# A change to a kernel

A Trainium2 kernel in raw Bass. Each change is traced through the code before it is run; then its result is given, and at the end why.

## The inputs

From the reference program:

~~~python
D_MODEL = 1024
BATCH = 1
SEQ = 512
DEPTH = 2
CHUNK = 64
Q_BLOCK = 128
EPS = 1e-6
NEG_INF = -1e30
MLA_HEADS = 8
QK_NOPE = 64
QK_ROPE = 32
V_HEAD = 64
Q_LORA = 256
KV_LORA = 128
ROPE_THETA = 10000.0
MLA_WIDTH = MLA_HEADS * V_HEAD
POOL_WINDOWS = (2, 4, 8, 16)
POOL_GROUPS = 4
POOL_GROUP_DIM = 64
POOL_WIDTH = POOL_GROUPS * POOL_GROUP_DIM
POOL_MAX_WIN = 16
SGU_BLOCK = 128
SGU_GROUPS = 4
SGU_GROUP_DIM = 64
SGU_WIDTH = SGU_GROUPS * SGU_GROUP_DIM
CONV_K = 3
CONV_WIDTH = 256
N_BRANCH = 4
D_FF = ((8 * D_MODEL + 3 * 256 - 1) // (3 * 256)) * 256
IN_SIZES = (Q_LORA, KV_LORA, QK_ROPE, POOL_WIDTH, SGU_WIDTH, SGU_WIDTH,
            CONV_WIDTH, CONV_WIDTH, CONV_WIDTH, N_BRANCH * D_MODEL)
IN_WIDTH = sum(IN_SIZES)
N_A = DEPTH // 2
N_B = DEPTH - N_A
LEFT_CHUNKS = 8
BAND = (LEFT_CHUNKS + 1) * CHUNK
PAD = LEFT_CHUNKS * CHUNK
D_RNN = D_MODEL
LRU_BLOCKS = 8
LRU_BW = D_RNN // LRU_BLOCKS
CONV_W = 4
LRU_C = 8.0
N_HEADS = 16
HEAD_DIM = D_MODEL // N_HEADS
def setup_inputs(seed=0):
    out = dict(first_inputs(seed))
    for name, value in second_inputs(seed + 1).items():
        if name != "x":
            out[name + "_2"] = value
    return out
def setup_inputs(seed=0):
    import zlib
    import numpy as np
    out = dict(_drawn_inputs(seed))
    spreads = {}
    factors = {'g_cq': 6.738,
     'g_ckv': 4.102,
     'a_norm_2': 4.298,
     'a_conv_b_2': 3.94,
     'a_b_gate_2': 8.0,
     'kv_norm_2': 8.0,
     'k_norm_2': 8.0,
     'b_norm_2': 8.0,
     'b_q_norm_2': 8.0,
     'b_rel_bias_2': 8.0}
    for name, (base, spread) in spreads.items():
        noise = np.random.default_rng([zlib.crc32(name.encode()), seed]).standard_normal(out[name].shape)
        drawn = base * np.exp(spread * noise) if base else spread * noise
        out[name] = __import__('jax').numpy.asarray(drawn.astype(out[name].dtype))
    for name, factor in factors.items():
        out[name] = (out[name] * factor).astype(out[name].dtype)
    return out
~~~

## The kernel

This version passes the check below. Parts that the changes do not touch are left out, as marked.

~~~python
import concourse.bass as bass
from concourse import mybir
from contextlib import ExitStack
F32 = mybir.dt.float32
F32R = mybir.dt.float32r
ALU = mybir.AluOpType
ACT = mybir.ActivationFunctionType
AX = mybir.AxisListType
P = 128
S = 512
D = 1024
DT = D // P
SCORE_AT = ((1, 384), (2, 0), (1, 0), (0, 0))
PROBS = 10 * P
V_BANK = ((4, 5, 0, 1), (2, 3, 6, 7))
POOL_BANK = (4, 7, 7, 4)
# ... lines 17 to 22 stand in the diff
H1, NOPE, ROPE, VH = 8, 64, 32, 64
QK = NOPE + ROPE
FT = 22
CHUNKS = (8, 8, 6)
U_IN, U_SLOTS, U_YA, U_OUT = 18, 6 * H1 - 1, DT // 2, DT
U_FFN = 2 * FT + DT * len(CHUNKS)
U_LAYER = U_IN + U_SLOTS + U_YA + U_OUT + U_FFN
QK0, UV1 = 14, 17
S_OUTS, S_PARTS = tuple(8 * h + h // 2 for h in range(H1)), tuple(2 * h + h // 2 for h in range(H1))
# ... lines 32 to 37 stand in the diff
U_SECOND = U_AIN + U_AGATE + U_AOUT + U_MLP + U_K + U_V + U_Q + U_O + U_MLP
NU = L1 * U_LAYER + U_SECOND
B2 = L1 * U_LAYER
_names = []
for _l in range(L1):
# ... lines 43 to 46 left out
VCOL, NV = {}, 0
# ... lines 48 to 61 left out
SPLIT, SRC, _at, _src = {}, {}, 0, 0
# ... lines 63 to 67 left out
    SPLIT[_n], SRC[_n] = _at, _src
    _at += _t
    _src += _t * _v
XDONE = {"post_mix0": 0, "post_ffn0": 8, "post_mix1": 16, "post_ffn1": 24, "a_out": 32, "mlp0": 40, "b_out": 48, "mlp1": 56}
def build(nc, xT, w_all, vecs, cossin, win_fix, pool_w, sgu_wT, sgu_b, sgu_g, bias2, outT):
    base = (nc.sbuf_base + 31) // 32 * 32
    place = [base]
    def at(name, shape, dt, offset):
        return nc.alloc_sbuf_tensor_at(name, shape, dt, offset=offset)
# ... lines 77 to 81 left out
    KB = 1024
    X = at("X", [P, DT, S], F32, room(16 * KB))
    w_hi = at("w_hi", [P, WSLOTS, UNIT], F32R, room(WSLOTS * 4 * KB))
    ow = room(WSLOTS * 4 * KB)
    w_raw = at("w_raw", [P, WSLOTS, UNIT], F32, ow)
    w_lo = at("w_lo", [P, WSLOTS, UNIT], F32R, ow)
    oh = room(32 * KB)
    H_hi = at("H_hi", [P, DT, S], F32R, oh)
    H_lo = at("H_lo", [P, DT, S], F32R, oh + 16 * KB)
    probs2 = at("probs2", [P, 4, PROBS], F32, oh)
    probsT2 = at("probsT2", [P, 2, 3 * S], F32, oh + 4 * (3 * PROBS + 1280))
    o1 = room(32 * KB)
# ... lines 94 to 102 left out
    oy = room(40 * KB)
    Y_hi = at("Y_hi", [P, 10, S], F32R, oy)
    Y_lo = at("Y_lo", [P, 10, S], F32R, oy + 20 * KB)
# ... lines 106 to 109 left out
    o3 = room(30 * KB)
# ... lines 111 to 123 left out
    Dn = at("Dn", [P, DT, S], F32, o3)
    recp = at("recp", [P, DT, 520], F32, o3)
    lru_t = at("lru_t", [P, DT, S], F32, o3)
    lru_u = at("lru_u", [P, 4, S], F32, o3 + 18 * KB)
    fa = at("fa", [P, 2, S], F32, o3 + 16 * KB)
# ... lines 129 to 134 stand in the diff
    RS = at("RS", [P, S], F32, room(2 * KB))
    og = room(6 * KB)
    ACC = at("ACC", [P, S], F32, og)
    SQ = at("SQ", [P, 2, S], F32, og + 2 * KB)
    G = at("G", [P, 3, S], F32, og)
    XS = at("XS", [P, 2, S], F32, room(4 * KB))
    V = at("V", [P, NV], F32, room(NV * 4))
# ... lines 142 to 156 left out
    with ctx:
        ps = ctx.enter_context(nc.psum_tensor("ps", [P, 8, S], F32))
        def sem(n):
            return ctx.enter_context(nc.semaphore(n))
        w_loaded = [sem(f"w_loaded{i}") for i in range(WSLOTS)]
        w_hi_ready, w_lo_ready, w_used, unit_out = sem("w_hi_ready"), sem("w_lo_ready"), sem("w_used"), sem("unit_out")
        w_lo_half = sem("w_lo_half")
# ... lines 164 to 167 left out
        x_done = sem("x_done")
# ... lines 169 to 172 left out
        src_ready = sem("src_ready")
        hi_ready = sem("hi_ready")
        lo_ready = sem("lo_ready")
        chain = sem("chain")
        a_chain = sem("a_chain")
        part_mm, out_free = sem("part_mm"), sem("out_free")
        br_mm, br_act, br_vec = sem("br_mm"), sem("br_act"), sem("br_vec")
        s_ready, max_ready, exp_done, s_free = sem("s_ready"), sem("max_ready"), sem("exp_done"), sem("s_free")
        p_ready, t_done, pt_a, pt_v, pv_done = sem("p_ready"), sem("t_done"), sem("pt_a"), sem("pt_v"), sem("pv_done")
        sig_done = sem("sig_done")
        merged, merged_hi, merged_lo = sem("merged"), sem("merged_hi"), sem("merged_lo")
        f_lin, f_act = sem("f_lin"), sem("f_act")
        lru_act, lru_vec = sem("lru_act"), sem("lru_vec")
        lru_mm, lru_sig, lru_tanh, lru_exp = sem("lru_mm"), sem("lru_sig"), sem("lru_tanh"), sem("lru_exp")
        rec_tap, lru_sq = sem("rec_tap"), sem("lru_sq")
        lru_sum, lru_root, gelu_done = sem("lru_sum"), sem("lru_root"), sem("gelu_done")
        eps_ready = sem("eps_ready")
        post_inv, post_turned = sem("post_inv"), sem("post_turned")
        hn_sq, hn_mm, hn_mean, hn_root, hn_inv, hn_row, hn_turned, hn_done = (
            sem("hn_sq"), sem("hn_mm"), sem("hn_mean"), sem("hn_root"), sem("hn_inv"), sem("hn_row"), sem("hn_turned"), sem("hn_done"))
        inv_wide = sem("inv_wide")
# ... lines 194 to 199 stand in the diff
            return ap.bitcast(F32)
        def score(j, lo, hi):
            bank, c = SCORE_AT[j]
            return ps[:, bank, c + lo:c + hi]
# ... lines 204 to 242 left out
        def bank(o):
# ... lines 244 to 246 left out
        UAO = B2 + DT + U_AGATE + DT
# ... lines 248 to 252 left out
        UM0 = UAO + U_AOUT
        UK = UM0 + U_MLP
        UVV = UK + U_K
# ... lines 256 to 261 stand in the diff
            eng.dma_start(V[:], vecs).then_inc(consts_loaded, 16)
            eng.dma_start(w_raw[:, 0, :], w_all[0]).then_inc(w_loaded[0], 16)
            for k in range(DT):
                eng.dma_start(X[:, k, :], xT[k * P:(k + 1) * P, :]).then_inc(x_loaded[k], 16)
            for s in range(1, WSLOTS):
                eng.dma_start(w_raw[:, s, :], w_all[s]).then_inc(w_loaded[s], 16)
            eng.dma_start(CS[:], cossin).then_inc(tables_loaded, 16)
            eng.dma_start(winfix[:], win_fix).then_inc(tables_loaded, 16)
            with eng.Fori(1, NU // WSLOTS) as i:
                for s in range(WSLOTS):
                    eng.wait_ge(w_used, i * WSLOTS + (s - WSLOTS + 1))
                    eng.dma_start(w_raw[:, s, :], w_all[bass.ds(i * WSLOTS + s, 1)].rearrange("o p n -> (o p) n")).then_inc(w_loaded[s], 16)
            for k in range(DT):
                eng.wait_ge(x_done, XDONE["mlp1"] + k + 1)
# ... lines 276 to 278 left out
        def _(eng):
# ... lines 280 to 297 left out
            def low(u, s):
                eng.wait_ge(w_hi_ready, u + 1)
                nc.gpsimd.tensor_tensor(w_lo[:, s, 0:UNIT // 2], w_raw[:, s, 0:UNIT // 2], f(w_hi[:, s, 0:UNIT // 2]),
                                        ALU.subtract).then_inc(w_lo_half, 1)
                nc.gpsimd.tensor_tensor(w_lo[:, s, UNIT // 2:UNIT], w_raw[:, s, UNIT // 2:UNIT], f(w_hi[:, s, UNIT // 2:UNIT]),
                                        ALU.subtract).then_inc(w_lo_ready, 1)
            def lows(a, b):
                first, last = -(-a // WSLOTS), b // WSLOTS
                for u in range(a, first * WSLOTS):
                    low(u, u % WSLOTS)
                with eng.Fori(first, last) as i:
                    for s in range(WSLOTS):
                        low(i * WSLOTS + s, s)
                for u in range(last * WSLOTS, b):
                    low(u, u % WSLOTS)
            def pooled(name):
                n, b, pb, t, on_pe = NORMS[name]
                eng.wait_ge(std_ready, n)
                for k in range(t - 1):
                    eng.wait_ge(sqp_ready, pb + k + 1)
                    if k == 0:
                        i = nc.gpsimd.tensor_copy(ACC[:], SQ[:, k % 2, :])
                    else:
                        eng.wait_ge(sq_pooled, pb + k)
                        i = nc.gpsimd.tensor_tensor(ACC[:], ACC[:], SQ[:, k % 2, :], ALU.add)
# ... lines 323 to 334 stand in the diff
                eng.wait_ge(inv_ready, h + 1)
                if h >= 2:
                    eng.wait_ge(t_done, 2 * H1 + h - 1)
# ... lines 338 to 341 left out
            for h in range(H2):
                if h + 2 < H2:
                    widened(h + 2)
                eng.wait_ge(hi_ready, SPLIT["att2"] + h + 1)
# ... lines 346 to 354 stand in the diff
                if isinstance(u, int) and u >= NU:
                    return
                act.wait_ge(w_loaded[c % WSLOTS], (u - (c % WSLOTS)) * (16 // WSLOTS) + 16)
                nc.scalar.activation(w_hi[:, c % WSLOTS, :], w_raw[:, c % WSLOTS, :], ACT.Copy).then_inc(w_hi_ready, 1)
            def tick(u, c=None):
                split_weights(u + AHEAD, (u if c is None else c) + AHEAD)
            def norm_tile(name, src, ready, k, split, dst):
# ... lines 362 to 366 left out
                if on_pe:
                    nc.scalar.activation(dst(k), src(k), ACT.Copy, scale=v(name, k)).then_inc(hi_ready, 1)
# ... lines 369 to 377 left out
            def norm(name, src, ready, d, split=None, dst=None, meanwhile=None, by_token=False, after=None):
                n, b, pb, t, on_pe = NORMS[name]
                for k in range(t):
                    norm_tile(name, src, ready, k, split, dst)
                    if after:
                        after(k)
                norm_root(name, d, meanwhile, by_token)
# ... lines 385 to 395 left out
            def x_tile(name, done):
                return lambda k: norm_tile(name, lambda k: X[:, k, :], (x_done, XDONE[done]), k, True, H_dst)
            def tick_and_split(u0, tile):
                for k in range(DT):
                    tick(u0 + k)
                    if k:
                        tile(k - 1)
# ... lines 403 to 443 left out
            def slot(l, h):
# ... lines 445 to 454 left out
                for j in range(4):
                    w = P * (j + 1)
                    i = nc.scalar.activation(probs[:, off:off + w], score(j, 0, w), ACT.Exp, bias=st[:, g % 2, j:j + 1],
                                             scale=QK ** -0.5, accum_out=st[:, g % 2, 4 + j:5 + j])
# ... lines 459 to 484 left out
            for l in range(L1):
# ... lines 486 to 521 left out
                for t in range(2):
                    for q in range(2):
                        r = slice(64 * q, 64 * q + 64)
                        i = nc.scalar.activation(Y_hi[r, 4 + t, :], ps[r, POOL_BANK[2 * t + q], :], ACT.Copy,
                                                 scale=V[r, VCOL[f"pool_scale{l}"] + t:VCOL[f"pool_scale{l}"] + t + 1])
# ... lines 527 to 673 left out
            lru_hi(1)
            gelu(6)
            tick(UAO)
            lru_hi(2)
# ... lines 678 to 708 stand in the diff
            tick(UK)
            norm_root("kv_norm", D, by_token=True)
            def head_raw(i, u, b, dst, scale):
                act.wait_ge(w_used, u + 1)
                if i >= 2:
                    act.wait_ge(hn_mm, i - 1)
                nc.scalar.activation(SQ[:, i % 2, :], ps[:, b, :], ACT.Square)
                nc.scalar.activation(dst, ps[:, b, :], ACT.Copy, scale=scale).then_inc(hn_sq, 1)
# ... lines 717 to 741 left out
            for k in (6, 7):
                nc.scalar.activation(H_hi[:, k, :], X[:, k, :], ACT.Copy, scale=v("b_norm", k)).then_inc(hi_ready, 1)
# ... lines 744 to 753 left out
            attention(2 * H1, H2)
            for k in range(DT):
                if k >= 2:
# ... lines 757 to 770 stand in the diff
                    pe.wait_ge(unit_out, free)
                s = c % WSLOTS
                for k in range(tiles):
                    if squares:
                        squares(k)
                    if ready is not None:
                        pe.wait_ge(made, ready + (step * (k + 1)))
                    if by_half and k == tiles // 2:
                        pe.wait_ge(w_lo_ready, u + 1)
                    m = three(out, w_hi[:, s, k * P:(k + 1) * P], w_lo[:, s, k * P:(k + 1) * P], xh(k), xl(k), k == 0, k == tiles - 1)
                m.then_inc(w_used, 1)
# ... lines 782 to 791 left out
            def in_pairs(u0, xh, xl, made, ready):
# ... lines 793 to 795 left out
                for k in range(DT):
                    pe.wait_ge(made, ready + k + 1)
                    first = product(u0, k, xh, xl)
                    second = product(u0 + 1, k, xh, xl)
# ... lines 800 to 826 left out
            def join_late(u0, n, xh, xl, ready, wide=5, late=1):
                last = u0 + n - 1
# ... lines 829 to 847 left out
            Hh, Hl = (lambda k: H_hi[:, k, :]), (lambda k: H_lo[:, k, :])
            Yh, Yl = (lambda k: Y_hi[:, k, :]), (lambda k: Y_lo[:, k, :])
# ... lines 850 to 862 left out
            def norm(name):
                n, b, pb, t, on_pe = NORMS[name]
                pe.wait_ge(sq_added, b + t)
                if n:
                    pe.wait_ge(std_ready, n)
                MM(ps[:, 7, :], ones[:], ACC[:], start=True, stop=True).then_inc(ssum_ready, 1)
# ... lines 869 to 1111 left out
            def gates(q):
# ... lines 1113 to 1124 left out
                m.then_inc(w_used if q % 2 else lru_mm, 1)
# ... lines 1126 to 1131 left out
            gates(2)
            gelu_unit(1)
            gates(3)
            for n in range(2, DT):
# ... lines 1136 to 1154 stand in the diff
                if i:
                    pe.wait_ge(hn_mean, i)
                else:
                    pe.wait_ge(eps_ready, 1)
                for j in range(4):
                    m = MM(ps[:, 7, 2 * j:2 * j + 2], SQ[:, i % 2, j * P:(j + 1) * P], ones64[:, 0:P:HD2], start=True, stop=True)
                m.then_inc(hn_mm, 1)
            def head_turn(i):
# ... lines 1163 to 1165 left out
                for j in range(4):
                    m = nc.tensor.transpose(ps[:, 6, j * P:(j + 1) * P], XS[:, 0, j * P:(j + 1) * P], ident[:])
                m.then_inc(hn_turned, 1)
            def between(i, at=4):
                def one(k):
                    if k == at:
                        if i % 8 >= 2:
                            head_turn(i - 2)
# ... lines 1174 to 1180 stand in the diff
            for j in range(4):
                m = MM(ps[:, 7, j:j + 1], ACC[:, j * P:(j + 1) * P], ones[:, 0:1], start=True, stop=True)
            m.then_inc(ssum_ready, 1)
# ... lines 1184 to 1187 left out
            for half in range(2):
                for q in range(4):
                    u = UVV + 4 * half + q
                    pe.wait_ge(w_lo_ready, u + 1)
# ... lines 1192 to 1196 left out
                    for k in range(2):
                        wh, wl = w_hi[:, u % 4, k * S:(k + 1) * S], w_lo[:, u % 4, k * S:(k + 1) * S]
# ... lines 1199 to 1204 left out
                        for i in range(4):
                            t = slice(i * P, (i + 1) * P)
                            first, last = q == 0 and k == 0, q == 3 and k == 1
# ... lines 1208 to 1229 left out
            o_tile(7).then_inc(w_used, 1)
            gemm(UO + 1, DT - 1, Yh, Yl)
            mlp(1, UM1)
        @block.vector
        def _(dve):
            VE = nc.vector
            links = [0]
            def link(ins):
# ... lines 1238 to 1254 stand in the diff
                n, b, pb, t, on_pe = NORMS[name]
                dve.wait_ge(sq_ready, b + k + 1)
                if k == 0:
                    i = VE.tensor_copy(ACC[:], SQ[:, (b + k) % 2, :])
                else:
                    i = VE.tensor_tensor(ACC[:], ACC[:], SQ[:, (b + k) % 2, :], ALU.add)
# ... lines 1261 to 1266 left out
            def lo_gain(split, k, src, gain, hi, lo):
                dve.wait_ge(hi_ready, SPLIT[split] + k + 1)
# ... lines 1269 to 1425 left out
            def attended(l):
                def low(m):
                    dve.wait_ge(merged_hi, l * DT + m + 1)
                    VE.tensor_tensor(M_lo[:, m, :], XS[:, m % 2, :], f(M_hi[:, m, :]), ALU.subtract).then_inc(merged_lo, 1)
                    dve.wait_ge(merged_lo, l * DT + m + 1)
# ... lines 1431 to 1449 left out
            for l in range(L1):
# ... lines 1451 to 1546 left out
                def ffn(size, u0, i, off, lk, last=False):
# ... lines 1548 to 1550 left out
                    for j in range(size):
# ... lines 1552 to 1560 left out
                        k0 = SPLIT[f"ffn{l}"] + off + j + 1
# ... lines 1562 to 1686 left out
                product(n)
            lru_lo(7)
            def add_to_x(u, k, name):
                dve.wait_ge(w_used, u + 1)
# ... lines 1691 to 1724 stand in the diff
            mlp(0, UM0)
            dve.wait_ge(std_ready, NORMS["kv_norm"][0] + 1)
            e2 = hn[:, 3, :].rearrange("p (j n) -> p j n", n=2)
            for q in range(2):
                i = VE.tensor_scalar(e2[:, :, q:q + 1], ps[:, 7, 0:4].rearrange("p (j n) -> p j n", n=1), EPS / D, EPS * EPS, ALU.mult, ALU.add)
# ... lines 1730 to 1734 left out
            def head_mean(i):
                dve.wait_ge(hn_mm, i + 1)
                VE.scalar_tensor_tensor(hn[:, 0, :], ps[:, 7, 0:8], 1.0 / HD2, hn[:, 3, :], ALU.mult, ALU.add).then_inc(hn_mean, 1)
# ... lines 1738 to 1795 left out
            maxima(2)
            attention(H2)
            for k in range(8):
# ... lines 1799 to 1804 stand in the diff
    def blocks(w, rows, cols):
        return [w[r * P:(r + 1) * P][:, c] for r, c in zip(rows, cols)]
    def cols(c):
        return slice(c, c + P)
    K8 = range(DT)
    units = []
    def unit(parts):
        u = np.zeros((P, UNIT), np.float32)
        at = 0
        for b in parts:
            u[:, at:at + b.shape[1]] = b
            at += b.shape[1]
        units.append(u)
    def column(w, c, rows=K8):
        return [w[r * P:(r + 1) * P][:, c] for r in rows]
# ... lines 1820 to 1853 left out
    for m in range(8, 16):
        unit(column(w, cols(m * P)))
    for m in range(8):
        if m in (0, 2):
            unit([inp["a_w_gate_2"][0, n] for n in range(2 * m, 2 * m + 4)])
        unit(column(w, cols(m * P)))
# ... lines 1860 to 1870 stand in the diff
    for half in range(2):
        for q in range(4):
            unit(column(inp["w_kv_2"], slice(D + half * S, D + (half + 1) * S), range(2 * q, 2 * q + 2)))
    for m in range(DT):
        unit(column(inp["b_w_q_2"][0], cols(m * P)))
# ... lines 1876 to 1923 left out
~~~

## The check

Each version is built for the chip and then run in the instruction-level simulator with its race detector on. The run must end, and the outputs must be finite and agree with the reference within bounds. A version can fail by a data race, a semaphore race, a deadlock, NaN or inf, wrong values, a read of memory that it has not written, or a refusal by the build. The simulator fills memory that was never written with NaN and refuses most reads of bytes that still belong to an earlier tile.

## Change 1, to the kernel above

~~~diff
--- before.py
+++ after.py
@@ -17,6 +17,10 @@
 EPS = 1e-6
 NEG = -1e30
 UNIT = 8 * P
+HS = S // 2
+S1_, S2_, S4_, S3_ = range(4)
+COPY_G, COPY_R1, COPY_V, COPY_R2 = range(4)
+BANK_Q, BANK_G, BANK_V, BANK_R = 4, 5, 6, 7
 WSLOTS = 4
 AHEAD = 2
 L1 = 2
@@ -32,6 +36,8 @@
 N_OUT1, N_PART = 2 + 4 + S_OUTS[-1] + 7 + DT, 1 + S_PARTS[-1] + 2 + U_YA
 H2, HD2 = 16, 64
 QUARTERS = 4
+STAGES = 2 * QUARTERS
+PAIRS = 2 * (STAGES - 1)
 U_AIN, U_AGATE, U_AOUT = 16, 2, DT
 U_MLP = QUARTERS * 2 * DT
 U_K, U_V, U_Q, U_O = DT, 8, DT, DT
@@ -129,6 +135,14 @@
     fb = at("fb", [P, 2, S], F32, o3 + 20 * KB)
     V2 = at("V2", [P, 4, D], F32, o3)
     rel_bias = at("rel_bias", [P, H2, 2 * P], F32, o3 + 16 * KB)
+    T_hi = at("T_hi", [P, 4, 4, HS], F32R, o1)
+    T_raw = at("T_raw", [P, 4, 4, HS], F32, o1 + 16 * KB)
+    T_lo = at("T_lo", [P, 4, 4, HS], F32R, o1 + 16 * KB)
+    E_hi = at("E_hi", [P, 2, 4, S], F32R, o3)
+    E_at = (o3 + 24 * KB, oy + 16 * KB, oy + 36 * KB)
+    E_raw = (at("E_raw0", [P, 4, S], F32, E_at[0]), at("E_raw1", [P, 2, S], F32, E_at[1]), at("E_raw2", [P, 2, S], F32, E_at[2]))
+    E_lo = (at("E_lo0", [P, 4, S], F32R, E_at[0]), at("E_lo1", [P, 2, S], F32R, E_at[1]), at("E_lo2", [P, 2, S], F32R, E_at[2]))
+    cp = at("cp", [P, 4, HS], F32, o3 + 32 * KB)
     o_rs2 = room(2 * KB)
     RS2 = at("RS2", [P, S], F32, o_rs2)
     spread_inv = at("spread_inv", [P, 2, 2 * P], F32, o_rs2)
@@ -194,6 +208,10 @@
         inv_ready, scaled_done = sem("inv_ready"), sem("scaled_done")
         bias_loaded = sem("bias_loaded")
         stored = sem("stored")
+        t_raw, t_sum, t_hi, t_lo_v, t_lo_g = sem("t_raw"), sem("t_sum"), sem("t_hi"), sem("t_lo_v"), sem("t_lo_g")
+        st_sum, st_hi, st_lo = sem("st_sum"), sem("st_hi"), sem("st_lo")
+        st_mm, st_copy, st_c, st_lin = sem("st_mm"), sem("st_copy"), sem("st_c"), sem("st_lin")
+        d_mm, d_out = sem("d_mm"), sem("d_out")
         def v(name, k=0, n=1):
             return V[:, VCOL[name] + k:VCOL[name] + k + n]
         def f(ap):
@@ -256,6 +274,22 @@
         UQ = UVV + U_V
         UO = UQ + U_Q
         UM1 = UO + U_O
+        def pair_at(n, i, w):
+            return i * 4 + (PAIRS * n + w)
+        def pair_unit(U0, i, w, j=0):
+            return i * 16 + (U0 + 4 + 4 * w + j)
+        def loads(u, c):
+            return w_loaded[c % WSLOTS], (u - (c % WSLOTS)) * (16 // WSLOTS) + 16
+        def sums_of(t, w, o, n=1):
+            if w % 2 == 0:
+                return t[0][:, o:o + n, :]
+            return t[1 + o // 2][:, o % 2:o % 2 + n, :]
+        def up_tile(w, j):
+            return 4 * ((1 + w // 2) % 2) + 2 * (w % 2) + j
+        def down_tile(w, j):
+            return 4 * ((w // 2) % 2) + j
+        def down_half(n, i, w, d):
+            return i * 8 + ((2 * PAIRS + 4) * n + 2 * w + d // 2 + 1)
         block = ctx.enter_context(nc.Block())
         @block.sync
         def _(eng):
@@ -323,12 +357,48 @@
                     i.then_inc(sq_pooled, 1)
                 eng.wait_ge(sq_pooled, pb + t - 1)
                 eng.sem_inc(sq_pooled, 1)
+            def low_pair(n, U0, i, w):
+                u, q, c = pair_unit(U0, i, w), pair_at(n, i, w), U0 + 4 + 4 * w
+                s2, s1 = c % WSLOTS, (c + 1) % WSLOTS
+                eng.wait_ge(w_hi_ready, u + 2)
+                eng.wait_ge(st_sum, q * 4 + 3)
+                nc.gpsimd.tensor_tensor(w_lo[:, s1, S:UNIT], w_raw[:, s1, S:UNIT], f(w_hi[:, s1, S:UNIT]), ALU.subtract).then_inc(w_lo_half, 1)
+                eng.wait_ge(st_sum, q * 4 + 4)
+                nc.gpsimd.tensor_tensor(w_lo[:, s2, S:UNIT], w_raw[:, s2, S:UNIT], f(w_hi[:, s2, S:UNIT]), ALU.subtract).then_inc(w_lo_half, 1)
+                nc.gpsimd.tensor_tensor(w_lo[:, s1, 0:S], w_raw[:, s1, 0:S], f(w_hi[:, s1, 0:S]), ALU.subtract).then_inc(w_lo_ready, 1)
+                for m, o in enumerate((S1_, S2_, S4_, S3_)):
+                    if m < 3:
+                        eng.wait_ge(st_hi, q * 3 + (m + 1))
+                    nc.gpsimd.tensor_tensor(sums_of(E_lo, w, o), sums_of(E_raw, w, o), f(E_hi[:, w % 2, o:o + 1, :]),
+                                            ALU.subtract).then_inc(st_lo if m else w_lo_ready, 1)
+            def low_mlp(n, U0):
+                def low_tokens(t):
+                    eng.wait_ge(t_hi, 4 * n + t + 2)
+                    nc.gpsimd.tensor_tensor(T_lo[:, t, :, :], T_raw[:, t, :, :], f(T_hi[:, t, :, :]), ALU.subtract).then_inc(t_lo_g, 1)
+                def window(i, w):
+                    low_pair(n, U0, i, w)
+                    if isinstance(i, int) and i == 0 and w == 0:
+                        low_tokens(2)
+                    for j in (2, 3):
+                        low(pair_unit(U0, i, w, j), (U0 + j) % WSLOTS)
+                low_tokens(1)
+                for w in range(4):
+                    window(0, w)
+                with eng.Fori(1, QUARTERS - 1) as i:
+                    for w in range(4):
+                        window(i, w)
+                for w in range(2):
+                    window(QUARTERS - 1, w)
+                for u in range(U0 + 60, U0 + U_MLP):
+                    low(u, u % WSLOTS)
             at = 0
             for name, u0 in DOUBLE:
                 lows(at, u0 + 4)
                 pooled(name)
                 at = u0 + 4
-            lows(at, UO)
+            lows(at, UM0 + 4)
+            low_mlp(0, UM0)
+            lows(UK, UO)
             low(UO, 0)
             low(UO + 1, 1)
             def widened(h):
@@ -346,9 +416,8 @@
                 nc.gpsimd.tensor_tensor(of_tiles(Y_lo, h // 2, h), scaled2(h), f(of_tiles(Y_hi, h // 2, h)), ALU.subtract).then_inc(lo_ready, 1)
                 if h in (4, 7):
                     low(UO + 2 + (h > 4), 2 + (h > 4))
-            with eng.Fori(UO // WSLOTS + 1, NU // WSLOTS) as i:
-                for s in range(WSLOTS):
-                    low(i * WSLOTS + s, s)
+            lows(UO + 4, UM1 + 4)
+            low_mlp(1, UM1)
         @block.scalar
         def _(act):
             def split_weights(u, c):
@@ -678,31 +747,99 @@
             gelu(7)
             for k in range(3, DT):
                 lru_hi(k)
+            def tokens_split(n, k):
+                nc.scalar.activation(T_raw[:, 0:3:2, k, :], X[:, k, :].rearrange("p (h c) -> p h c", c=HS), ACT.Copy,
+                                     scale=v(f"mlp{n}", k)).then_inc(t_raw, 1)
             for k in range(1, DT):
                 tick(UAO + k)
                 x_tile("mlp0", "a_out")(k - 1)
+                if k <= 4:
+                    tokens_split(0, k - 1)
             def mlp(n, U0):
                 x_tile(f"mlp{n}", "b_out" if n else "a_out")(DT - 1)
                 tick(U0)
                 norm_root(f"mlp{n}", D)
-                def quarter(i, first, last):
-                    for j in range(8):
-                        u = i * 16 + (U0 + j)
-                        if j or not first:
-                            tick(u, U0 + j)
+                def hi_second(i, w):
+                    u, c = pair_unit(U0, i, w), U0
+                    act.wait_ge(*loads(u, c))
+                    nc.scalar.activation(w_hi[:, c % WSLOTS, S:UNIT], w_raw[:, c % WSLOTS, S:UNIT], ACT.Copy).then_inc(w_hi_ready, 1)
+                def hi_unit(i, w, j):
+                    split_weights(pair_unit(U0, i, w, j), U0 + j)
+                def hi_sum(i, w, o, m=1):
+                    act.wait_ge(st_sum, pair_at(n, i, w) * 4 + (o + m))
+                    nc.scalar.activation(E_hi[:, w % 2, o:o + m, :], sums_of(E_raw, w, o, m), ACT.Copy).then_inc(st_hi, 1)
+                def copied(i, w, which):
+                    q, u = pair_at(n, i, w), pair_unit(U0, i, w)
+                    if which == COPY_G:
+                        if not isinstance(q, int) or q:
+                            act.wait_ge(st_lin, q * 2)
                         act.wait_ge(w_used, u + 1)
-                        nc.scalar.activation(fa[:, j % 2, :], ps[:, (U0 + j) % 4, :], ACT.Relu).then_inc(f_act, 1)
-                        act.wait_ge(src_ready, i * 8 + (SRC[f"mlp{n}"] + j + 1))
-                        nc.scalar.activation(Y_hi[:, j, :], XS[:, j % 2, :], ACT.Copy).then_inc(hi_ready, 1)
-                    if last and n == 0:
-                        tick_and_split(i * 16 + (U0 + 8), x_tile("kv_norm", "mlp0"))
-                        return
-                    for m in range(8):
-                        tick(i * 16 + (U0 + 8 + m), U0 + 8 + m)
-                quarter(0, True, False)
+                    elif which == COPY_R1:
+                        act.wait_ge(w_used, u + 2)
+                    else:
+                        act.wait_ge(st_mm, q * 4 + (1 if which == COPY_V else 2))
+                    b = {COPY_G: BANK_G, COPY_V: BANK_V}.get(which, BANK_R)
+                    nc.scalar.activation(cp[:, which, :], ps[:, b, 0:HS], ACT.Copy).then_inc(st_copy, 1)
+                def squared(i, w, a):
+                    act.wait_ge(st_lin, pair_at(n, i, w) * 2 + (a + 1))
+                    nc.scalar.activation(XS[:, a, :], fb[:, a, :], ACT.Square).then_inc(src_ready, 1)
+                    nc.scalar.activation(Y_hi[:, up_tile(w, 1 - a), :], fb[:, a, :], ACT.Square).then_inc(hi_ready, 1)
+                def relu(j):
+                    act.wait_ge(w_used, U0 + j + 1)
+                    nc.scalar.activation(fa[:, j % 2, :], ps[:, (U0 + j) % 4, :], ACT.Relu).then_inc(f_act, 1)
+                def up_hi(j):
+                    act.wait_ge(src_ready, SRC[f"mlp{n}"] + j + 1)
+                    nc.scalar.activation(Y_hi[:, j, :], XS[:, j % 2, :], ACT.Copy).then_inc(hi_ready, 1)
+                def window(i, w, last=False):
+                    hi_unit(i, w, 3)
+                    copied(i, w, COPY_G)
+                    copied(i, w, COPY_R1)
+                    copied(i, w, COPY_V)
+                    if last:
+                        hi_unit(i, w, 4)
+                        hi_unit(i, w, 5)
+                    else:
+                        hi_second(i, w + 1)
+                        hi_unit(i, w, 5)
+                        hi_sum(i, w + 1, S1_)
+                        hi_sum(i, w + 1, S2_)
+                    copied(i, w, COPY_R2)
+                    if not last:
+                        hi_sum(i, w + 1, S4_, 2)
+                    squared(i, w, 0)
+                    hi_unit(i, w, 6)
+                    squared(i, w, 1)
+                relu(0)
+                act.wait_ge(t_sum, n + 1)
+                for t in (3, 0, 1, 2):
+                    nc.scalar.activation(T_hi[:, t, :, :], T_raw[:, t, :, :], ACT.Copy).then_inc(t_hi, 1)
+                tick(U0 + 1)
+                up_hi(0)
+                relu(1)
+                hi_second(0, 0)
+                hi_unit(0, 0, 1)
+                hi_sum(0, 0, S1_)
+                hi_sum(0, 0, S2_)
+                hi_sum(0, 0, S4_, 2)
+                up_hi(1)
+                relu(2)
+                hi_unit(0, 0, 2)
+                up_hi(2)
+                relu(3)
+                up_hi(3)
+                for w in range(4):
+                    window(0, w)
                 with act.Fori(1, QUARTERS - 1) as i:
-                    quarter(i, False, False)
-                quarter(QUARTERS - 1, False, True)
+                    for w in range(4):
+                        window(i, w)
+                window(QUARTERS - 1, 0)
+                window(QUARTERS - 1, 1, True)
+                split_weights(U0 + 63, U0 + 63)
+                if n == 0:
+                    for k in range(7):
+                        x_tile("kv_norm", "mlp0")(k)
+                        if k in (1, 3):
+                            tick(U0 + 62 + k // 2)
             mlp(0, UM0)
             act.dma_start(rel_bias[:], bias2).then_inc(bias_loaded, 16)
             x_tile("kv_norm", "mlp0")(DT - 1)
@@ -757,14 +894,16 @@
                     tick(UO + k)
                 if k:
                     x_tile("mlp1", "b_out")(k - 1)
+                    if k <= 4:
+                        tokens_split(1, k - 1)
             mlp(1, UM1)
         @block.tensor
         def _(pe):
             MM = nc.tensor.matmul
-            def three(out, wh, wl, xh, xl, start, stop):
-                MM(out, wh, xh, start=start, stop=False)
-                MM(out, wh, xl, start=False, stop=False)
-                return MM(out, wl, xh, start=False, stop=stop)
+            def three(out, wh, wl, xh, xl, start, stop, resumed=False):
+                MM(out, wh, xh, start=start, stop=False, skip_group_check=resumed)
+                MM(out, wh, xl, start=False, stop=False, skip_group_check=resumed)
+                return MM(out, wl, xh, start=False, stop=stop, skip_group_check=resumed)
             def unit(u, c, out, xh, xl, tiles, free, ready=None, squares=None, step=1, made=lo_ready, by_half=False):
                 pe.wait_ge(w_lo_half if by_half else w_lo_ready, u + 1)
                 if free is not None:
@@ -1136,19 +1275,86 @@
                 gelu_unit(n)
             join_late(UAO, 3, Yh, Yl, SPLIT["lru"])
             gemm(UAO + 3, DT - 3, Yh, Yl)
+            def half_product(bank, wh, wl, xh, xl, fresh=True):
+                for k in range(4):
+                    c = slice(k * P, (k + 1) * P)
+                    m = three(ps[:, bank, 0:HS], wh[:, c], wl[:, c], xh(k), xl(k), fresh and k == 0, k == 3, not fresh)
+                return m
+            def tokens(t):
+                return (lambda k: T_hi[:, t, k, :]), (lambda k: T_lo[:, t, k, :])
+            def half_of_h(k0, h):
+                r = slice(h * HS, (h + 1) * HS)
+                return (lambda k: H_hi[:, k0 + k, r]), (lambda k: H_lo[:, k0 + k, r])
             def mlp(n, U0):
-                def quarter(i, first):
-                    for j in range(8):
-                        unit(i * 16 + (U0 + j), U0 + j, ps[:, (U0 + j) % 4, :], Hh, Hl, 8, i * 16 + (U0 + j - 3),
-                             SPLIT[f"mlp_in{n}"] if first and j == 0 else None)
-                        if first and j == 0:
-                            norm(f"mlp{n}")
-                    for m in range(8):
-                        c = U0 + 8 + m
-                        unit(i * 16 + c, c, ps[:, c % 4, :], Yh, Yl, 8, i * 16 + (c - 3), None if m else i * 8 + SPLIT[f"mlp{n}"])
-                quarter(0, True)
-                with pe.Fori(1, QUARTERS) as i:
-                    quarter(i, False)
+                def slot_part(c, a):
+                    s = c % WSLOTS
+                    return w_hi[:, s, a * S:(a + 1) * S], w_lo[:, s, a * S:(a + 1) * S]
+                def sum_part(w, o):
+                    return E_hi[:, w % 2, o, :], sums_of(E_lo, w, o)[:, 0, :]
+                def down(c, a, b, y0):
+                    wh, wl = slot_part(c, a)
+                    for k in range(4):
+                        r = slice(k * P, (k + 1) * P)
+                        m = three(ps[:, b, :], wh[:, r], wl[:, r], Y_hi[:, y0 + k, :], Y_lo[:, y0 + k, :], k == 0, k == 3)
+                    return m
+                def window(i, w):
+                    u, q = pair_unit(U0, i, w), pair_at(n, i, w)
+                    c, y0 = U0, down_tile(w, 0)
+                    later = not isinstance(q, int) or q > 0
+                    pe.wait_ge(w_lo_half, u + 1)
+                    if later:
+                        pe.wait_ge(st_c, q * 2)
+                    half_product(BANK_Q, *slot_part(c + 1, 1), *half_of_h(4, 0))
+                    pe.wait_ge(w_lo_half, u + 2)
+                    half_product(BANK_G, *slot_part(c, 1), *tokens(3)).then_inc(w_used, 1)
+                    pe.wait_ge(w_lo_ready, u + 1)
+                    if later:
+                        pe.wait_ge(st_lin, q * 2)
+                    half_product(BANK_R, *slot_part(c + 1, 0), *half_of_h(0, 0)).then_inc(w_used, 1)
+                    pe.wait_ge(w_lo_ready, u + 2)
+                    half_product(BANK_V, *sum_part(w, S1_), *tokens(0)).then_inc(st_mm, 1)
+                    pe.wait_ge(w_lo_half, u + 3)
+                    pe.wait_ge(unit_out, u)
+                    if w % 2 == 0:
+                        pe.wait_ge(lo_ready, i * 8 + (SPLIT[f"mlp{n}"] + 4 + 2 * w))
+                    down(c + 2, 0, 0, y0).then_inc(d_mm, 1)
+                    pe.wait_ge(st_lo, q * 3 + 1)
+                    pe.wait_ge(st_copy, q * 4 + 2)
+                    half_product(BANK_R, *sum_part(w, S2_), *tokens(1), fresh=False).then_inc(st_mm, 1)
+                    pe.wait_ge(st_lo, q * 3 + 2)
+                    pe.wait_ge(st_copy, q * 4 + 3)
+                    half_product(BANK_V, *sum_part(w, S4_), *half_of_h(4, 1), fresh=False).then_inc(st_mm, 1)
+                    pe.wait_ge(w_lo_ready, u + 3)
+                    down(c + 2, 1, 1, y0).then_inc(w_used, 1)
+                    pe.wait_ge(st_lo, q * 3 + 3)
+                    pe.wait_ge(st_copy, q * 4 + 4)
+                    half_product(BANK_R, *sum_part(w, S3_), *tokens(2), fresh=False).then_inc(st_mm, 1)
+                    pe.wait_ge(w_lo_half, u + 4)
+                    down(c + 3, 0, 2, y0).then_inc(d_mm, 1)
+                    pe.wait_ge(w_lo_ready, u + 4)
+                    down(c + 3, 1, 3, y0).then_inc(w_used, 1)
+                for j in range(4):
+                    unit(U0 + j, U0 + j, ps[:, (U0 + j) % 4, :], Hh, Hl, 8, U0 + j - 3, None if j else SPLIT[f"mlp_in{n}"])
+                    if j == 0:
+                        norm(f"mlp{n}")
+                pe.wait_ge(t_lo_v, 2 * (n + 1))
+                pe.wait_ge(t_lo_g, 2 * (n + 1))
+                for w in range(4):
+                    window(0, w)
+                with pe.Fori(1, QUARTERS - 1) as i:
+                    for w in range(4):
+                        window(i, w)
+                for w in range(2):
+                    window(QUARTERS - 1, w)
+                for f_ in range(4):
+                    u = U0 + 60 + f_
+                    pe.wait_ge(unit_out, u - 1)
+                    if f_ == 0:
+                        pe.wait_ge(lo_ready, SPLIT[f"mlp{n}"] + 32)
+                    pe.wait_ge(w_lo_half, u + 1)
+                    down(u, 0, 2 * (f_ % 2), 4).then_inc(d_mm, 1)
+                    pe.wait_ge(w_lo_ready, u + 1)
+                    down(u, 1, 2 * (f_ % 2) + 1, 4).then_inc(w_used, 1)
             mlp(0, UM0)
             def head_sums(i):
                 pe.wait_ge(hn_sq, i + 1)
@@ -1174,7 +1380,7 @@
                         if i % 8:
                             head_sums(i - 1)
                 return one
-            unit(UK, UK, ps[:, UK % 4, :], Hh, Hl, 8, UK - 3, SPLIT["kv_norm"])
+            unit(UK, UK, ps[:, UK % 4, :], Hh, Hl, 8, UK - 1, SPLIT["kv_norm"])
             n, b, pb, t, on_pe = NORMS["kv_norm"]
             pe.wait_ge(sq_added, b + t)
             pe.wait_ge(std_ready, n)
@@ -1238,17 +1444,6 @@
                 links[0] += 1
                 ins.then_inc(chain, 1)
                 dve.wait_ge(chain, links[0])
-            def looped(n, per, body):
-                base = links[0]
-                with dve.Fori(0, n) as i:
-                    k = [0]
-                    def lk(ins):
-                        k[0] += 1
-                        ins.then_inc(chain, 1)
-                        dve.wait_ge(chain, i * per + (base + k[0]))
-                    body(i, lk)
-                assert k[0] == per, (k[0], per)
-                links[0] = base + n * per
             def out_of(u):
                 dve.sem_inc(unit_out, 1)
             def add_squares(name, k):
@@ -1691,34 +1886,135 @@
                 VE.tensor_tensor(X[:, k, :], X[:, k, :], ps[:, u % 4, :], ALU.add).then_inc(x_done, 1)
                 dve.wait_ge(x_done, XDONE[name] + k + 1)
                 dve.sem_inc(unit_out, 1)
+            def token_sums(n, k):
+                g1, g2 = v(f"mlp{n}", k), v(f"mlp{n}", k + 4)
+                early_, late = X[:, k + 4, 0:HS], X[:, k + 4, HS:S]
+                dve.wait_ge(t_raw, 4 * n + k + 1)
+                link(VE.scalar_tensor_tensor(T_raw[:, 0, k, :], X[:, k, HS:S], g1, T_raw[:, 0, k, :], ALU.mult, ALU.subtract))
+                VE.scalar_tensor_tensor(T_raw[:, 2, k, :], late, g2, T_raw[:, 2, k, :], ALU.mult, ALU.subtract)
+                link(VE.scalar_tensor_tensor(T_raw[:, 1, k, :], late, g2, T_raw[:, 0, k, :], ALU.mult, ALU.subtract))
+                i = VE.scalar_tensor_tensor(T_raw[:, 3, k, :], early_, g2, T_raw[:, 1, k, :], ALU.mult, ALU.subtract)
+                if k == 3:
+                    i.then_inc(t_sum, 1)
             for k in range(8):
                 add_to_x(UAO + k, k, "a_out")
                 add_squares("mlp0", k)
                 x_lo("mlp_in0", "mlp0", k)
+                if k in (4, 5):
+                    token_sums(0, k - 4)
             def mlp(n, U0):
+                def low_tokens(t, h):
+                    dve.wait_ge(t_hi, 4 * n + h)
+                    VE.tensor_tensor(T_lo[:, t, :, :], T_raw[:, t, :, :], f(T_hi[:, t, :, :]), ALU.subtract).then_inc(t_lo_v, 1)
+                def up(j):
+                    dve.wait_ge(f_act, L1 * FT + 4 * n + j + 1)
+                    dve.sem_inc(unit_out, 1)
+                    k0 = SPLIT[f"mlp{n}"] + j + 1
+                    link(VE.tensor_tensor(fb[:, 0, :], fa[:, j % 2, :], RS[:], ALU.mult))
+                    VE.tensor_tensor(XS[:, j % 2, :], fb[:, 0, :], fb[:, 0, :], ALU.mult).then_inc(src_ready, 1)
+                    dve.wait_ge(src_ready, SRC[f"mlp{n}"] + j + 1)
+                    dve.wait_ge(hi_ready, k0)
+                    VE.tensor_tensor(Y_lo[:, j, :], XS[:, j % 2, :], f(Y_hi[:, j, :]), ALU.subtract).then_inc(lo_ready, 1)
+                    dve.wait_ge(lo_ready, k0)
+                def weight_sum(i, w, o):
+                    q, c = pair_at(n, i, w), U0
+                    second, first = c % WSLOTS, (c + 1) % WSLOTS
+                    a21, a22 = w_raw[:, second, None, 0:S], w_raw[:, second, None, S:UNIT]
+                    a11, a12 = w_raw[:, first, None, 0:S], w_raw[:, first, None, S:UNIT]
+                    s1, s2 = sums_of(E_raw, w, S1_), sums_of(E_raw, w, S2_)
+                    if o == S1_:
+                        if not isinstance(q, int) or q >= 2:
+                            dve.wait_ge(st_mm, q * 4 - 4)
+                        dve.wait_ge(*loads(pair_unit(U0, i, w), c))
+                        x = VE.tensor_tensor(s1, a21, a22, ALU.add)
+                    elif o == S2_:
+                        dve.wait_ge(*loads(pair_unit(U0, i, w, 1), c + 1))
+                        dve.wait_ge(st_sum, q * 4 + 1)
+                        x = VE.tensor_tensor(s2, s1, a11, ALU.subtract)
+                    elif o == S4_:
+                        dve.wait_ge(st_sum, q * 4 + 2)
+                        x = VE.tensor_tensor(sums_of(E_raw, w, S4_), a12, s2, ALU.subtract)
+                    else:
+                        x = VE.tensor_tensor(sums_of(E_raw, w, S3_), a11, a21, ALU.subtract)
+                    x.then_inc(st_sum, 1)
+                def c11(i, w):
+                    dve.wait_ge(st_copy, pair_at(n, i, w) * 4 + 2)
+                    VE.tensor_tensor(fa[:, 0, 0:HS], ps[:, BANK_Q, 0:HS], cp[:, COPY_R1, :], ALU.add).then_inc(st_c, 1)
+                def c12(i, w):
+                    q = pair_at(n, i, w)
+                    dve.wait_ge(st_copy, q * 4 + 4)
+                    dve.wait_ge(st_mm, q * 4 + 3)
+                    VE.tensor_tensor(fa[:, 0, HS:S], ps[:, BANK_V, 0:HS], cp[:, COPY_R2, :], ALU.add).then_inc(st_c, 1)
+                def c2(i, w):
+                    dve.wait_ge(st_mm, pair_at(n, i, w) * 4 + 4)
+                    VE.tensor_tensor(fa[:, 1, HS:S], ps[:, BANK_R, 0:HS], cp[:, COPY_V, :], ALU.add).then_inc(unit_out, 1)
+                    VE.tensor_tensor(fa[:, 1, 0:HS], ps[:, BANK_R, 0:HS], cp[:, COPY_G, :], ALU.add).then_inc(unit_out, 1)
+                def linear(i, w, a):
+                    if a:
+                        dve.wait_ge(unit_out, pair_unit(U0, i, w, 3))
+                    else:
+                        dve.wait_ge(st_c, pair_at(n, i, w) * 2 + 2)
+                    VE.scalar_tensor_tensor(fb[:, a, :], fa[:, a, :], 0.0, RS[:], ALU.max, ALU.mult).then_inc(st_lin, 1)
+                def low(i, w, a):
+                    k = up_tile(w, 1 - a)
+                    dve.wait_ge(hi_ready, i * 8 + (SPLIT[f"mlp{n}"] + 4 + 2 * w + a + 1))
+                    VE.tensor_tensor(Y_lo[:, k, :], XS[:, a, :], f(Y_hi[:, k, :]), ALU.subtract).then_inc(lo_ready, 1)
+                def down(i, w, d):
+                    m = 4 * (w % 2) + d
+                    if d % 2:
+                        dve.wait_ge(w_used, pair_unit(U0, i, w, 2 + d // 2) + 1)
+                    else:
+                        dve.wait_ge(d_mm, down_half(n, i, w, d))
+                    VE.tensor_tensor(X[:, m, :], X[:, m, :], ps[:, d, :], ALU.add).then_inc(unit_out if d % 2 else d_out, 1)
+                def window(i, w):
+                    c11(i, w)
+                    if not isinstance(i, int) or i < QUARTERS - 1 or w == 0:
+                        weight_sum(i, w + 1, S1_)
+                        weight_sum(i, w + 1, S2_)
+                        down(i, w, 0)
+                        weight_sum(i, w + 1, S4_)
+                        weight_sum(i, w + 1, S3_)
+                    else:
+                        down(i, w, 0)
+                    c12(i, w)
+                    linear(i, w, 0)
+                    down(i, w, 1)
+                    low(i, w, 0)
+                    c2(i, w)
+                    linear(i, w, 1)
+                    dve.wait_ge(d_out, down_half(n, i, w, 0))
+                    down(i, w, 2)
+                    low(i, w, 1)
+                    down(i, w, 3)
+                    dve.wait_ge(d_out, down_half(n, i, w, 2))
+                    dve.wait_ge(unit_out, pair_unit(U0, i, w, 4))
                 link(root(f"mlp{n}", RS[:]))
-                def ups(i, lk):
-                    for j in range(8):
-                        dve.wait_ge(f_act, i * 8 + (L1 * FT + n * 32 + j + 1))
-                        dve.sem_inc(unit_out, 1)
-                        k0 = SPLIT[f"mlp{n}"] + j + 1
-                        lk(VE.tensor_tensor(fb[:, 0, :], fa[:, j % 2, :], RS[:], ALU.mult))
-                        VE.tensor_tensor(XS[:, j % 2, :], fb[:, 0, :], fb[:, 0, :], ALU.mult).then_inc(src_ready, 1)
-                        dve.wait_ge(src_ready, i * 8 + (SRC[f"mlp{n}"] + j + 1))
-                        dve.wait_ge(hi_ready, i * 8 + k0)
-                        VE.tensor_tensor(Y_lo[:, j, :], XS[:, j % 2, :], f(Y_hi[:, j, :]), ALU.subtract).then_inc(lo_ready, 1)
-                        dve.wait_ge(lo_ready, i * 8 + k0)
-                def body(i, lk):
-                    ups(i, lk)
-                    for m in range(8):
-                        c = U0 + 8 + m
-                        dve.wait_ge(w_used, i * 16 + (c + 1))
-                        VE.tensor_tensor(X[:, m, :], X[:, m, :], ps[:, c % 4, :], ALU.add).then_inc(unit_out, 1)
-                        dve.wait_ge(unit_out, i * 16 + (c + 1))
-                looped(QUARTERS - 1, 8, body)
-                ups(QUARTERS - 1, link)
+                token_sums(n, 2)
+                token_sums(n, 3)
+                up(0)
+                low_tokens(3, 1)
+                for o in (S1_, S2_, S4_, S3_):
+                    weight_sum(0, 0, o)
+                low_tokens(0, 2)
+                up(1)
+                up(2)
+                up(3)
+                for w in range(4):
+                    window(0, w)
+                with dve.Fori(1, QUARTERS - 1) as i:
+                    for w in range(4):
+                        window(i, w)
+                window(QUARTERS - 1, 0)
+                window(QUARTERS - 1, 1)
                 for m in range(8):
-                    add_to_x(U0 + 16 * (QUARTERS - 1) + 8 + m, m, f"mlp{n}")
+                    u = U0 + 60 + m // 2
+                    if m % 2:
+                        dve.wait_ge(w_used, u + 1)
+                    else:
+                        dve.wait_ge(d_mm, down_half(n, QUARTERS - 1, 2, 0) + m // 2)
+                    VE.tensor_tensor(X[:, m, :], X[:, m, :], ps[:, m % 4, :], ALU.add).then_inc(x_done, 1)
+                    dve.wait_ge(x_done, XDONE[f"mlp{n}"] + m + 1)
+                    dve.sem_inc(unit_out if m % 2 else d_out, 1)
                     if n == 0:
                         add_squares("kv_norm", m)
                         x_lo("kv_norm", "kv_norm", m)
@@ -1799,6 +2095,8 @@
                 add_to_x(UO + k, k, "b_out")
                 add_squares("mlp1", k)
                 x_lo("mlp_in1", "mlp1", k)
+                if k in (4, 5):
+                    token_sums(1, k - 4)
             mlp(1, UM1)
 def lay_out(inp):
     import numpy as np
@@ -1860,11 +2158,18 @@
     for m in range(DT):
         unit(column(inp["a_w_out_2"][0], cols(m * P)))
     def mlp(l):
-        for q in range(QUARTERS):
-            for j in range(8):
-                unit(column(inp["w_up_2"][l], cols((8 * q + j) * P)))
-            for m in range(DT):
-                unit(column(inp["w_down_2"][l], cols(m * P), range(8 * q, 8 * q + 8)))
+        up, down = inp["w_up_2"][l], inp["w_down_2"][l]
+        def downs(e, ms):
+            for m in ms:
+                unit(column(down, cols(m * P), range(4 * e, 4 * e + 4)) + column(down, cols((m + 1) * P), range(4 * e, 4 * e + 4)))
+        for j in range(4):
+            unit(column(up, cols(j * P)))
+        for e in range(1, STAGES):
+            for h in range(2):
+                for j in range(2):
+                    unit(column(up, cols((4 * e + 2 * h + j) * P)))
+                downs(e - 1, (4 * h, 4 * h + 2))
+        downs(STAGES - 1, (0, 2, 4, 6))
     mlp(0)
     for m in range(DT):
         unit(column(inp["w_kv_2"], cols(m * P)))
~~~

### Trace

1. The hunks in order.
 - Constants: HS=256, sum and copy indices, banks 4 to 7, STAGES=8, PAIRS=14.
 - SBUF: T_* at o1, E_hi at o3, E_raw/E_lo at o3+24K and oy+16K/36K, cp at o3+32K.
 - New semaphores and index helpers.
 - GpSimd: low_pair, low_mlp.
 - ScalarE: tokens_split and a new mlp.
 - TensorE: resumed groups, new mlp, UK free count UK-1.
 - VectorE: token_sums, new mlp, `looped` removed.
 - lay_out: new unit order for the mlp.

2. Is the algebra right? Slot c+1 holds A11/A12 and slot c holds A21/A22. lay_out puts the even tile in slot c, and `up_tile(w, 1 - a)` sends row a=0 to the odd tile, which agrees. `token_sums` gives T0=B12-B11, T1=B22-T0, T2=B22-B12, T3=B21-T1. The sums are S1=A21+A22, S2=S1-A11, S4=A12-S2, S3=A11-A21. The banks hold Q=A12·B21, G=A22·T3, R=A11·B11, V=S1·T0; then R+=S2·T1, V+=S4·B22, R+=S3·T2. c11=Q+R1, c12=V+R2, C22=R+copyV, C21=R+copyG. This is Winograd's form with the sign of the fourth product turned, so it is exact.

3. Do the resumed groups accumulate? `start` is `fresh and k == 0`, so R and V begin with start=True and later parts add. The Trainium skill's PSUM page says a first_mm clears a whole bank × quadrant; within a window no other group starts in banks 6 or 7, so the bits survive.

4. Unit counts. Windows cover 14·4=56 units after the first four, so U0+4..U0+59; four finals end at U0+63, matching U_MLP=64. w_hi_ready runs in order: tick(U0+1) makes U0+3, hi_second U0+4, hi_units U0+5 and U0+6, window 0 U0+7, U0+8, U0+9, U0+10. The last window (u=U0+56) makes U0+59..62, then `split_weights(U0 + 63`. For n=0 two ticks make UK and UK+1.

5. GpSimd counts. low_pair gives w_lo_half twice (s1 upper, s2 upper) and w_lo_ready twice (s1 lower, S1). The PE waits u+1, u+2 on each in that order. st_lo counts three per pair. In-place writes: a12 is overwritten after st_sum 4q+3, when S4 has read it; a11 after 4q+4. DMA into slot c follows w_used u+1, whose product waited on w_lo_half u+2, hence on all four sums. Closed.

6. E buffers. Pair q reuses the place of q-2; weight_sum S1 waits `st_mm, q * 4 - 4`, the end of pair q-2. E_raw1 and E_raw2 fill exactly tiles 8 and 9 of Y_hi and Y_lo, and the MLP uses tiles 0..7. Each E read by ScalarE precedes GpSimd's overwrite through st_hi.

7. PSUM banks 4 to 7. Q and V are rewritten after st_c 2q, R after st_lin 2q, which follows both c2 reads. G's old copy is covered by the preceding window's st_copy wait of 4. Inside a window R resumes after st_copy 2 and 4, V after 3. c12 waits st_mm 3 and c2 waits 4. For the first window, bank 7 held the norm sums; `t_lo_v` comes after root on VectorE. No conflict remains.

8. Banks 0 to 3 and unit_out. A window starts at u; d=1 gives u+1, c2 gives u+3, d=3 gives u+4. linear(1) waits u+3 and the PE waits u before its first down. Finals: f_=0 waits U0+59, after down(1), so banks 0 and 1 are read; f_=1 waits U0+60 for banks 2 and 3; f_=2 waits U0+61, after m=1; f_=3 waits U0+62, after m=3. UK waits UK-1, after m=5, covering banks 0 and 1. The later K units follow the kv_norm splits, which include m=7. Closed.

9. d_mm and d_out. Each mlp has 28+4=32. The final wait is 24+4+1=29 plus m//2, which agrees. X tile m returns after two windows, and the d_out and unit_out waits at each window's end order that read.

10. Splits. lo_ready is 4+28=32; the waits are +4 (w=0), +8 (w=2), +8i, and +32 at the end. Downs read tiles 0..3 for w=0,1 while squares write 4..7, then swap. hi_ready counts agree, and src_ready gains 4+28. f_act uses 4n, matching four relus per mlp. XS and fb are rewritten only after low() passed hi_ready and after the reads.

11. Could the engines deadlock? ScalarE asks for unit u+4 after COPY_V; w_used u+1 and u+2 are already out. Its sum waits need VectorE after c11, which needs only st_copy 2. VectorE's down(0) needs the PE's first down, fed by the prior window's hi_unit(6) and by low(j=2). COPY_R2 precedes the PE's S3 product, and GpSimd's third sum needs st_sum 4, which follows down(0). At the start ScalarE waits t_sum before tick(U0+1), and VectorE makes t_sum before up(0). No cycle.

12. Tokens. t_hi order 3,0,1,2 matches VectorE waits 1 and 2 and GpSimd waits 3 and 4. token_sums 0 and 1 run after X tiles 4 and 5, and 2 and 3 after all eight. The linked writes order the reads of T0 and T1; t_sum sits on the last.

13. Does placement collide? E_raw0 ends at o3+32K and cp at o3+36K, while `o3 = room(30 * KB)`. If RS2 and RS followed at once, cp would overwrite RS. Lines 111-123 are left out; rel_bias already reaches o3+32K and lives beside spread_inv in the attention, which suggests further room between. Whether it reaches 36K cannot be seen. Likewise other names at o1 are unseen; T is written only after a finished a_out or b_out tile.

14. Operands: GpSimd touches SBUF only; each VectorE instruction has at most one PSUM input; shapes [P,1,S] and [P,2,HS] match. GpSimd `lows` ranges join at UM0+4, UK, UO+4, UM1+4. The rel_bias DMA follows x_done of tile 6, after all uses of fa, fb and E.

15. Forecast: every printed count and order closes. The riskiest access is cp beyond the 30 KiB of o3, closed only by inference from rel_bias; among visible ones it is R's reuse, closed by `pe.wait_ge(st_lin, q * 2)`. A pass is expected.

Verdict before the run: it passes the check (chance of passing: 80 in 100).

### Result

The version passed the check. It also gave the right result on a Trainium2 chip.

## Why change 1 passed

A near version failed with a data race:

~~~text
PsumBankConflict: PSUM bank conflict (core 0): PE WRITE(ps) and the earlier DVE READ(ps) both use PSUM bank 0, partitions 0-31, and nothing orders them: the earlier instruction is DVE instruction #1372 and engine PE is only synchronized with DVE instructions through #1369.
Prior Instruction I-22115 : DVE TensorTensor wait:S[d_mm]>=31 out=[dt.float32@X_49_set+2048:[[4096, 128], [1, 512]]] in=[dt.float32@X_49_set+2048:[[4096, 128], [1, 512]], dt.float32@ps_set:[[4096, 128], [1, 512]]] op=AluOpType.add  update:S[x_done]++1
[cut]
~~~

From that version to this one:

~~~diff
--- before.py
+++ after.py
@@ -1381,5 +1381,5 @@
                             head_sums(i - 1)
                 return one
-            unit(UK, UK, ps[:, UK % 4, :], Hh, Hl, 8, UK - 3, SPLIT["kv_norm"])
+            unit(UK, UK, ps[:, UK % 4, :], Hh, Hl, 8, UK - 1, SPLIT["kv_norm"])
             n, b, pb, t, on_pe = NORMS["kv_norm"]
             pe.wait_ge(sq_added, b + t)
~~~

The weakest place is the hand-over from the last down products to `unit(UK, UK, ps[:, UK % 4, :]`. UK is 380, so it writes bank 0.

In the kernel before the change each unit gave one `unit_out`, so `UK - 3` meant that unit UK-4, the last user of that bank, was read. Now a down unit fills two banks, and VectorE counts `unit_out` only for odd m; even m goes to `d_out`. The count is U0+60 before the last eight adds, then U0+61, 62, 63 and 64 after m=1, 3, 5 and 7, with UK = U0+64. Bank 0 is last read at m=4 (`ps[:, m % 4, :]`). So `UK - 3` is met after m=1, and even the wait of the last down unit reaches only m=3. `UK - 1` is met after m=5, which follows m=4 on the same engine.

The near version's message names this pair: a VectorE add waiting `d_mm>=31`, which is 29 + 4//2, so m=4, with X offset 2048 = 4·512, against a TensorE write to bank 0. The two versions differ in that wait alone.

The rule, from the message and the Trainium skill's PSUM page, is that accesses by two engines to one bank and quadrant must be ordered. The page adds that the hardware does not arbitrate; the near version on a chip is not run.

The trace in hindsight. The forecast was right. Step 8 decided it: it counted `UK waits UK-1, after m=5, covering banks 0 and 1`, which is the line that the near version lacks. Step 13 rested on left-out lines: whether `cp`, ending at o3+36K, stays clear of RS2 and RS was inferred from `rel_bias`. The pass and the right chip result settle that doubt for these inputs. Step 15 named R's reuse as the riskiest visible access; that access closes as stated, though the near version broke at UK.

To carry over. When a change makes one unit fill two PSUM banks while only one of the two reads raises the free count, recount the wait of the next code that uses those banks, and check which read its old offset now stands for.
